# A change to a kernel

A Trainium2 kernel in raw Bass. Each change is traced through the code before it is run; then its result is given, and at the end why.

## The inputs

From the reference program:

~~~python
D_MODEL = 1024
BATCH = 1
SEQ = 512
DEPTH = 2
GRID_W = 64
CTX_LEN = 256
N_EVEN = (DEPTH + 1) // 2
N_ODD = DEPTH // 2
HEAD_DIM = 64
ATTN_HEADS = (D_MODEL // 2) // HEAD_DIM
ATTN_KV_HEADS = ATTN_HEADS // 4
ATTN_GROUP = ATTN_HEADS // ATTN_KV_HEADS
WINDOW = 128
ATTN_BLOCK = 128
ROPE_BASE = 10000.0
HGRN_EXPAND = 128
HGRN_WIDTH = D_MODEL // 2
HGRN_HEADS = HGRN_WIDTH // HGRN_EXPAND
HGRN_DK = HGRN_EXPAND
HGRN_DV = HGRN_EXPAND
CHUNK = 64
RET_HEADS = 4
RET_DK = D_MODEL // RET_HEADS
RET_DV = 2 * RET_DK
RET_BASE = 10000.0
FFN_HIDDEN = -(-8 * D_MODEL // (3 * 256)) * 256
A_Q = ATTN_HEADS * HEAD_DIM
A_KV = ATTN_KV_HEADS * HEAD_DIM
EVEN_PARTS = (('a_q', A_Q), ('a_k', A_KV), ('a_v', A_KV), ('b_q', HGRN_WIDTH), ('b_ff', HGRN_WIDTH),
              ('b_fb', HGRN_WIDTH), ('b_i', HGRN_WIDTH), ('b_g', HGRN_WIDTH))
EVEN_IN = A_Q + 2 * A_KV + 5 * HGRN_WIDTH
EVEN_OUT = A_Q + HGRN_HEADS * HGRN_DV
ODD_OUT = RET_HEADS * RET_DV
EPS = 1e-6
DEPTH_2 = 1
def setup_inputs(seed=0):
    out = dict(first_inputs(seed))
    for name, value in second_inputs(seed + 1).items():
        if name != "x":
            out[name + "_2"] = value
    return out
def setup_inputs(seed=0):
    import zlib
    import numpy as np
    out = dict(_drawn_inputs(seed))
    spreads = {}
    factors = {'norm_g': 4.55,
     'attn_qk_norm_g': 8.0,
     'attn_sink': 8.0,
     'hgrn_out_norm_g': 8.0,
     'hgrn_lb': 8.0,
     'norm_w_2': 7.304,
     'ada_b_2': 8.0,
     'a_log_2': 2.966,
     'dn_norm_w_2': 8.0,
     'final_norm_w_2': 2.786}
    for name, (base, spread) in spreads.items():
        noise = np.random.default_rng([zlib.crc32(name.encode()), seed]).standard_normal(out[name].shape)
        drawn = base * np.exp(spread * noise) if base else spread * noise
        out[name] = jnp.asarray(drawn.astype(out[name].dtype))
    for name, factor in factors.items():
        out[name] = (out[name] * factor).astype(out[name].dtype)
    return out
~~~

## The kernel

This version passes the check below. Parts that the changes do not touch are left out, as marked.

~~~python
from collections import namedtuple
from contextlib import ExitStack
import numpy as np
import concourse.bass as bass
from concourse import mybir
F32 = mybir.dt.float32
F32R = mybir.dt.float32r
U32 = mybir.dt.uint32
ALU = mybir.AluOpType
ACT = mybir.ActivationFunctionType
AX_X = mybir.AxisListType.X
P = 128
D = 1024
DC = D // P
# ... lines 15 to 19 left out
SLOT = 2048
# ... lines 21 to 24 left out
def constants():
# ... lines 26 to 53 left out
    out["restart"] = np.broadcast_to((np.arange(TOK) % 64 != 0).astype(f), (P, TOK)).copy()
# ... lines 55 to 109 left out
Tile = namedtuple("Tile", "job t kc words index units first_unit start")
Job = namedtuple("Job", "name x_hi x_lo units act dve ready", defaults=(None, None, None))
class Ring:
    def __init__(self, plan):
# ... lines 114 to 116 left out
        self.begun = False
# ... lines 118 to 120 left out
class Map:
    def __init__(self, first, end):
        self.free = [(first, end)]
    def take(self, size):
        for n, (a, b) in enumerate(self.free):
# ... lines 126 to 139 left out
        self.part = part
# ... lines 141 to 147 left out
def wait(eng, sem, count):
    if not isinstance(count, int) or count > 0:
        eng.wait_ge(sem, count)
def over_tiles(eng, n, body, peel=0, unrolled=False):
# ... lines 152 to 161 left out
    if pairs > first:
        with eng.Fori(first, pairs) as i:
# ... lines 164 to 167 left out
def program(nc, io):
# ... lines 169 to 175 left out
    with ExitStack() as top:
        def sem(name):
            return top.enter_context(nc.semaphore(name))
# ... lines 179 to 192 left out
        stage = sb(top, "stage", [P, 2, SLOT])
# ... lines 194 to 204 left out
        hi_ready = sem("weights_hi_ready")
        lo_ready = sem("weights_lo_ready")
# ... lines 207 to 209 left out
        def issue(sp, parity_of, t_expr, src, index, words):
            wait(sp, lo_ready, t_expr - 1)
            sp.dma_start(stage[:, parity_of, 0:words], src[bass.ds(index, 1)].rearrange("o p n -> p (o n)"))\
                .then_inc(w_landed[parity_of], 16)
        def issue_next(sp, upto_tile):
            while ring.issued < min(upto_tile, len(plan)):
                src, index, words = plan[ring.issued]
                issue(sp, ring.issued % 2, ring.issued, src, index, words)
                ring.issued += 1
        def issue_stage(sp, n):
            if ring.issued == ring.tile + 2 and n > 4:
                src, first, words = plan[ring.issued]
                base = ring.issued
                pairs = (n - 2) // 2
                with sp.Fori(0, pairs) as i:
                    for j in range(2):
                        issue(sp, (base + j) % 2, 2 * i + (base + j), src, 2 * i + (first + j), words)
                ring.issued += 2 * pairs
            issue_next(sp, ring.tile + n + 2)
        def landed(eng, t, parity):
# ... lines 230 to 232 left out
            if half is not None:
                eng.wait_ge(w_landed[slot], 16 * (first + half))
            else:
                eng.wait_ge(w_landed[slot], 8 * (t - parity) + 16 * first)
# ... lines 237 to 251 left out
        def linear(name, x_hi, x_lo, units, evac_act=None, evac_dve=None, source=None, ahead=False,
# ... lines 253 to 255 left out
            words = kc * nt
            units_of = units if callable(units) else lambda t: units
            U = len(units_of(0))
            c0 = ring.unit
            with ExitStack() as scope:
                if ring.buffers is None:
                    w_hi = sb(scope, f"{name}_w_hi", [P, 2, words], F32R)
                    w_lo = sb(scope, f"{name}_w_lo", [P, 2, words], F32R)
                else:
                    w_hi, w_lo = ring.buffers
                begun = ring.begun
                ring.begun = ahead
                next_words = ring.plan[ring.tile + n][2] if ahead else 0
                def slot_of(t_parity):
                    return (ring.tile + t_parity) % 2
                acc = psum(scope, f"{name}_acc", [P, 2, 2, 512])
                made = source(scope) if source else None
                def results(j):
                    return [acc[:, (c0 + j * U + u) % 2] for u in range(U)]
                def counts(t):
                    return lambda u: t * U + (c0 + u + 1)
                with stage_block() as block:
# ... lines 278 to 288 left out
                    def _(act):
                        def round_hi(t, j, size=words):
                            slot = landed(act, t, j)
                            if not isinstance(t, int) or t >= 2:
                                act.wait_ge(unit_done, (t - 1) * U + c0)
                            nc.scalar.copy(w_hi[:, slot, 0:size], stage[:, slot, 0:size]).then_inc(hi_ready, 1)
                        if not begun:
                            round_hi(0, 0)
                        if made:
                            made["act"](act)
                        def body(t, j, last):
                            if not last:
                                round_hi(t + 1, 1 - j)
                            elif ahead:
                                round_hi(n, n % 2, next_words)
# ... lines 304 to 309 left out
                    def _(pool):
                        def take_lo(t, j, size=words):
                            pool.wait_ge(hi_ready, t + (ring.split + 1))
                            if not isinstance(t, int) or t >= 2:
                                wait(pool, unit_done, (t - 1) * U + c0)
                            slot = slot_of(j)
                            nc.gpsimd.tensor_tensor(w_lo[:, slot, 0:size], stage[:, slot, 0:size],
                                                    w_hi[:, slot, 0:size].bitcast(F32), ALU.subtract)\
                                .then_inc(lo_ready, 1)
                        def body(t, j, last):
                            if not (begun and isinstance(t, int) and t == 0):
                                take_lo(t, j)
                        over_tiles(pool, n, body, peel=1 if begun else 0, unrolled=side is not None)
                        if ahead:
                            take_lo(n, n % 2, next_words)
                    @block.tensor
                    def _(pe):
                        if made and made["pe"]:
                            made["pe"](pe)
                        def body(t, j, last):
                            hi = w_hi[:, slot_of(j), 0:words].rearrange("p (k n) -> p k n", k=kc)
                            lo = w_lo[:, slot_of(j), 0:words].rearrange("p (k n) -> p k n", k=kc)
                            for u, unit in enumerate(units_of(t)):
                                out = acc[:, (c0 + j * U + u) % 2]
                                if not isinstance(t, int) or c0 + t * U + u >= 2:
                                    wait(pe, unit_free, t * U + (c0 + u - 1))
                                if u == 0:
                                    pe.wait_ge(hi_ready, t + (ring.split + 1))
                                for part in ("hi", "lo"):
                                    if part == "lo" and u == 0:
                                        pe.wait_ge(lo_ready, t + (ring.tile + 1))
                                    w = hi if part == "hi" else lo
                                    for k in range(kc):
                                        if made and made["ready"] and part == "hi" and u == 0 and isinstance(t, int) and t == 0:
                                            pe.wait_ge(made["ready"], made["first"] + k + 1)
                                        for xi, x in enumerate((x_hi, x_lo) if part == "hi" else (x_hi,)):
                                            begin = part == "hi" and k == 0 and xi == 0
                                            end = part == "lo" and k == kc - 1
                                            if unit[0] == "F":
                                                for b, (s, m) in enumerate(unit[2]):
                                                    mm = nc.tensor.matmul(out[0:min(P, nt), b, 0:m],
                                                                          w[:, k, unit[1]:unit[1] + min(P, nt)],
                                                                          x[:, k, s:s + m], start=begin, stop=end)
                                            else:
                                                mm = nc.tensor.matmul(out[:, 0, 0:unit[3]], x[:, k, unit[1]],
                                                                      w[:, k, unit[2]:unit[2] + unit[3]],
                                                                      start=begin, stop=end)
                                mm.then_inc(unit_done, 1)
                        over_tiles(pe, n, body, peel=1 if made else 0, unrolled=side is not None)
                    @block.vector
                    def _(dve):
                        if made:
                            made["dve"](dve)
                        def body(t, j, last):
                            if side is not None:
                                side["dve"](dve, t)
                            if evac_dve:
                                evac_dve(dve, t, j, counts(t), results(j))
                        if evac_dve or side is not None:
                            over_tiles(dve, n, body, unrolled=side is not None)
            ring.tile += n
            ring.split += n
            ring.unit += n * U
        def chain(jobs, acc, ahead=False):
            w_hi, w_lo = ring.buffers
            begun = ring.begun
            ring.begun = ahead
            tiles, starts, place = [], {}, 0
            for job in jobs:
                n, kc, nt = shapes[job.name]
                assert plan[ring.tile][0] is io["w_" + SHARED.get(job.name, (job.name, 0))[0]]
                starts[job.name] = []
                for t in range(n):
                    starts[job.name].append(place)
                    units = job.units(t) if callable(job.units) else job.units
                    tiles.append(Tile(job, t, kc, kc * nt, ring.tile, units, ring.unit, place))
                    place += 3 * kc * len(units)
                    ring.tile += 1
                    ring.unit += len(units)
                ring.split += n
            end = ring.tile
            following = plan[end][2] if ahead else 0
            def unit_end(w, u):
# ... lines 393 to 437 stand in the diff
                    hi = w_hi[:, w.index % 2, 0:w.words].rearrange("p (k n) -> p k n", k=kc)
                    lo = w_lo[:, w.index % 2, 0:w.words].rearrange("p (k n) -> p k n", k=kc)
                    x_hi, x_lo = w.job.x_hi, w.job.x_lo
                    place = w.start
                    for u, unit in enumerate(w.units):
                        out = acc[:, (w.first_unit + u) % 2, :]
                        yield place
                        pe.wait_ge(unit_free, w.first_unit + u - 1)
                        if u == 0:
                            pe.wait_ge(hi_ready, w.index + 1)
                        for part in ("hi", "lo"):
                            if part == "lo" and u == 0:
                                pe.wait_ge(lo_ready, w.index + 1)
                            weights = hi if part == "hi" else lo
                            for k in range(kc):
                                if w.job.ready and part == "hi" and u == 0 and w.t == 0:
                                    pe.wait_ge(w.job.ready[0], w.job.ready[1] + k + 1)
                                for xi, x in enumerate((x_hi, x_lo) if part == "hi" else (x_hi,)):
                                    begin = part == "hi" and k == 0 and xi == 0
                                    last = part == "lo" and k == kc - 1
                                    if unit[0] == "F":
                                        mm = nc.tensor.matmul(out[0:min(P, nt), 0:LAT],
                                                              weights[:, k, unit[1]:unit[1] + min(P, nt)],
                                                              x[:, k, :], start=begin, stop=last)
                                    else:
                                        mm = nc.tensor.matmul(out[:, 0:unit[3]], x[:, k, unit[1]],
                                                              weights[:, k, unit[2]:unit[2] + unit[3]],
                                                              start=begin, stop=last)
                                    if last:
                                        mm.then_inc(unit_done, 1)
                                    place += 1
                                    yield place
            return dict(sp=of_sp, act=of_act, dve=of_dve, pool=of_pool, pe=of_pe, starts=starts, end=place)
        def share_weight_buffers(scope):
            def drop():
                ring.buffers = None
            shared_scopes[0] += 1
            ring.buffers = [sb(scope, f"shared{shared_scopes[0]}_w_{part}", [P, 2, SLOT], F32R) for part in ("hi", "lo")]
            scope.callback(drop)
        shared_scopes = [0]
        ALL = [(0, LAT), (LAT, CTX)]
# ... lines 479 to 483 left out
        def norm_split(x_of, groups, hi, lo, inputs=(), scales=None, home=None):
# ... lines 485 to 489 left out
            def source(scope):
# ... lines 491 to 497 left out
                def of_act(act):
# ... lines 499 to 507 left out
                    for b, (s, m, _, _) in enumerate(groups):
# ... lines 509 to 517 left out
                def of_pe(pe):
                    for landed_sem, count in inputs:
                        pe.wait_ge(landed_sem, count)
                    for c in range(DC):
                        pe.wait_ge(S["squares"], done["squares"] + c + 1)
                        for b, (s, m, _, _) in enumerate(groups):
# ... lines 524 to 526 left out
                def of_dve(dve):
# ... lines 528 to 535 left out
                    def low(c):
                        dve.wait_ge(S["hi"], done["hi"] + c + 1)
                        for s, m, _, b in groups:
                            last = nc.vector.scalar_tensor_tensor(
                                lo[:, c, s:s + m], scaled[:, c % 2, s:s + m], b(c),
                                hi[:, c, s:s + m].bitcast(F32), ALU.add, ALU.subtract)
# ... lines 542 to 565 left out
        def cut(src, hi, lo, chunks):
            base = cut_done[0]
            cut_done[0] += chunks
            def source(scope):
                def of_act(act):
                    with act.Fori(0, chunks) as c:
                        nc.scalar.copy(hi[:, bass.ds(c, 1), :], src[:, bass.ds(c, 1), :]).then_inc(cut_sem["hi"], 1)
                def of_dve(dve):
                    with dve.Fori(0, chunks) as c:
                        dve.wait_ge(cut_sem["hi"], c + (base + 1))
                        nc.vector.tensor_tensor(lo[:, bass.ds(c, 1), :], src[:, bass.ds(c, 1), :],
                                                hi[:, bass.ds(c, 1), :].bitcast(F32), ALU.subtract)\
# ... lines 578 to 582 left out
        def feed_forward(layer, x_hi, x_lo, segs, residual, source, in_side=None, out_side=()):
# ... lines 584 to 586 left out
            for half in (0, 1):
                base = ffn_done[0]
                ffn_done[0] += HALF
                with ExitStack() as scope:
                    h_hi = sb(scope, f"ffn{layer}{half}_hi", [P, HALF, T], F32R)
                    h_lo = sb(scope, f"ffn{layer}{half}_lo", [P, HALF, T], F32R)
                    with ExitStack() as inner:
                        gate = sb(inner, f"ffn{layer}{half}_gate", [P, T])
                        hidden = sb(inner, f"ffn{layer}{half}_hidden", [P, T])
                        def evac_act(act, t, j, count, res):
                            act.wait_ge(unit_done, count(0))
                            for b, (s, m) in enumerate(segs):
# ... lines 599 to 601 left out
                            nc.scalar.copy(h_hi[:, bass.ds(t, 1), :], hidden[:].rearrange("p (o n) -> p o n", o=1))\
                                .then_inc(ffn_sem["hi"], 1)
                        def evac_dve(dve, t, j, count, res):
# ... lines 605 to 607 left out
                            for b, (s, m) in enumerate(segs):
# ... lines 609 to 612 left out
                            nc.vector.tensor_tensor(h_lo[:, bass.ds(t, 1), :],
                                                    hidden[:].rearrange("p (o n) -> p o n", o=1),
                                                    h_hi[:, bass.ds(t, 1), :].bitcast(F32), ALU.subtract)\
                                .then_inc(ffn_sem["lo"], 1)
                        linear(f"f{layer}i{half}", x_hi, x_lo, feature_units(segs), evac_act, evac_dve,
                               source if half == 0 else None, ahead=True, side=in_side(inner) if in_side and half == 0 else None)
                    with ExitStack() as inner:
                        side = out_side[half](inner) if out_side else None
                        linear(f"f{layer}o{half}", h_hi, h_lo, [("F", 0, segs)], None, residual, ahead=half == 0,
                               side=side)
            weights.close()
        def add_residual(segs, gates, per_tile):
            def evac(dve, t, j, count, res):
                for u in range(per_tile):
                    dve.wait_ge(unit_done, count(u))
                    for b, (s, m) in enumerate(segs):
                        c = t * per_tile + u
                        x = x_lat[:, bass.ds(c, 1), :] if s == 0 else x_ctx[0][:, bass.ds(c, 1), :]
                        x = x.rearrange("p o n -> p (o n)")
                        last = nc.vector.scalar_tensor_tensor(
                            x, res[u][:, b, 0:m], gates[b][:, bass.ds(c, 1)], x, ALU.mult, ALU.add)
                    last.then_inc(unit_free, 1)
            return evac
# ... lines 636 to 657 left out
        def modulation(tiles, conds, buffer, product):
            slots = buffer.shape[1]
            base, slot_base, conds_base = mod_begun["sums"], list(mod_begun["slots"]), mod_begun["conds"]
            mod_begun["sums"] += sum(len(whos) for _, _, whos in tiles)
            mod_begun["conds"] += 1
            for n in range(len(tiles)):
                mod_begun["slots"][n % slots] += 1
            def sums_before(n):
                return base + sum(len(whos) for _, _, whos in tiles[:n])
# ... lines 667 to 671 left out
            def load(sp, n):
                if n >= slots:
                    sp.wait_ge(mod_summed, sums_before(n - slots + 1))
                layer, m, _ = tiles[n]
                sp.dma_start(buffer[:, n % slots, :], io["w_mod"][48 * layer + m])\
                    .then_inc(slot_landed[n % slots], 16)
            def sum_up(dve, n):
                layer, m, whos = tiles[n]
# ... lines 680 to 682 left out
                for i, v in enumerate(whos):
# ... lines 684 to 711 left out
        BOTH = (0, 1)
# ... lines 713 to 735 left out
        def gates_and_next(scope):
            tiles = [t for c in range(DC) for t in ((0, 40 + c, BOTH), (1, c, BOTH), (1, DC + c, BOTH))]
            made = modulation(tiles, sb(scope, "conds_c", [P, 2, D])[:], sb(scope, "mod_slots_c", [P, 2, D]),
                              psum(scope, "mod_product_c", [P, D])[:])
            return made["spread"](0, len(tiles), DC, scale_mixer_1)
# ... lines 741 to 754 left out
        def copy_units(buf, first, per_tile=2, func=ACT.Identity):
            def evac(act, t, j, count, res):
                for u in range(per_tile):
                    act.wait_ge(unit_done, count(u))
                    width = buf.shape[2]
                    for b, s in enumerate(range(0, width, 512)):
                        m = min(512, width - s)
                        last = nc.scalar.activation(
                            buf[:, bass.ds(t * per_tile + (first + u), 1), s:s + m],
                            res[u][:, b:b + 1, 0:m], func)
                    last.then_inc(unit_free, 1)
            return evac
# ... lines 767 to 793 left out
        def attend(tag, blocks, heads, q_copies, out_copies, width, kb_max, cols_out, scale, lse=None):
# ... lines 795 to 797 left out
            with ExitStack() as scope:
# ... lines 799 to 811 left out
                def slot_of(h):
                    n = heads[h]["column"] // 64
                    return slice(n, n + 1)
                def before(i, h, lag):
                    return i * H + (H + max(h + 1 - lag, 0))
                def key_blocks(i, h):
                    return sum(k[1] for k in heads[h]["keys"](i)) // P
                with stage_block() as block:
                    @block.tensor
                    def _(pe):
                        def scores(i, h):
# ... lines 823 to 825 left out
                            for b, (_, m, rhs, _) in enumerate(heads[h]["keys"](i)):
# ... lines 827 to 836 left out
                        def mix_values(i, h):
# ... lines 838 to 842 left out
                            for b, v in enumerate(heads[h]["values"](i)):
# ... lines 844 to 870 left out
                    def _(dve):
                        def read_scores(i, h):
# ... lines 873 to 880 left out
                            for b, (s, m, _, mask) in enumerate(head["keys"](i)):
# ... lines 882 to 893 left out
                        with dve.Fori(0, blocks) as i:
# ... lines 895 to 905 left out
                            if lse is not None:
                                dve.wait_ge(S["log"], i + 2)
                                nc.vector.tensor_tensor(lse[:, bass.ds(i, 1), :].rearrange("p o h -> p (o h)"),
                                                        log_total[:], minus_max[:], ALU.subtract)\
                                    .then_inc(S["lse"], 1)
                    @block.scalar
                    def _(act):
# ... lines 913 to 918 left out
                        def copy_turned(i, h):
# ... lines 920 to 922 left out
                            nc.scalar.copy(probs[:, h % 2, 0:n], p_turned[:, 0:n]).then_inc(S["turned_read"], 1)
                        def copy_out(i):
                            act.wait_ge(S["out"], i + 1)
                            for dst, src in out_copies(i - 1, p_out):
                                last = nc.scalar.copy(dst, src)
                            last.then_inc(S["out_read"], 1)
                        def block_of_queries(i, first):
                            act.wait_ge(S["scores"], i * H + H)
                            for dst, src in q_copies(i):
                                last = nc.scalar.copy(dst, src)
# ... lines 933 to 970 left out
        def evac_akv(act, t, j, count, res):
            act.wait_ge(unit_done, count(0))
            nc.scalar.copy(qk[:, 4, 0:LAT], res[0][:, 0, :])
            nc.scalar.copy(qk[:, 4, LAT:TOK], res[0][:, 1, 0:CTX]).then_inc(unit_free, 1)
            for b in range(6):
                act.wait_ge(unit_done, count(1 + b))
                nc.scalar.copy(v_pad[:, b + 1 if b < 4 else b + 2, :], res[1 + b][:, 0, 0:P]).then_inc(unit_free, 1)
        linear("akv", n_hi, n_lo, [("F", 0, ALL)] + [("T", slice(b * P, (b + 1) * P), P, P) for b in range(6)],
               evac_akv, loads=[(axial[:], "axial", hn["tables"]), (rotT[:], "rotT", hn["tables"]),
                                (ones64[:], "ones64", hn["tables"]), (window[:], "window", window_ready)])
        with ExitStack() as scope:
# ... lines 982 to 988 left out
            with stage_block() as block:
# ... lines 990 to 1006 left out
                def _(act):
                    def copy_context(c):
                        act.wait_ge(hn["normed"], c + 1)
                        ctx = qk[:, c, LAT:TOK] if c < 4 else k_pad[:, 2 * P + LAT:2 * P + TOK]
                        nc.scalar.copy(ctx, unit[:, c % 2, LAT:TOK]).then_inc(hn["context"], 1)
# ... lines 1012 to 1069 left out
        with ExitStack() as scope:
# ... lines 1071 to 1079 left out
            def head_of(h, with_lat):
                g = h // 4
                half = slice(64 * g, 64 * g + 64)
# ... lines 1083 to 1109 left out
        def head_norm(tag, heads, per, width, out, gain=None, gate=None, within=False, each=None):
            S = counted_from(head_norm_sem, {})
            segs = [(s, min(512, width - s)) for s in range(0, width, 512)]
            def source(scope):
# ... lines 1114 to 1116 left out
                def of_act(act):
                    def root(h):
# ... lines 1119 to 1121 left out
                        for b, (s, m) in enumerate(segs):
# ... lines 1123 to 1135 left out
                def of_pe(pe):
                    for h in range(heads):
                        if h >= 2:
                            pe.wait_ge(S["root"], h - 1)
                        for j in range(per):
                            n = h * per + j
                            pe.wait_ge(S["squares"], n + 1)
                            for b, (s, m) in enumerate(segs):
# ... lines 1144 to 1193 left out
        linear("bq", n_hi, n_lo, feature_units(ALL), copy_units(q_silu, 0, func=ACT.Silu), ahead=True,
               side=mixer_mod["spread"](0, 6, 2))
        linear("bg", n_hi, n_lo, feature_units(ALL), copy_units(g_silu, 0, func=ACT.Silu), ahead=True,
               side=mixer_mod["spread"](6, 6, 2))
        linear("bf", n_hi, n_lo, feature_units(ALL), copy_units(keep, 0, func=ACT.Sigmoid), ahead=True,
               side=mixer_mod["spread"](12, 12, 4, scale_ffn))
        def token_units(blocks, nt=256):
            return [("T", slice(b * P, (b + 1) * P), 0, nt) for b in range(blocks)]
        def copy_token_units(buf, blocks, first=0):
            def evac(act, t, j, count, res):
                for b in range(blocks):
                    act.wait_ge(unit_done, count(b))
                    nc.scalar.copy(buf[:, first + b, bass.ds(t * 256, 256)], res[b][:, 0, 0:256]).then_inc(unit_free, 1)
            return evac
# ... lines 1208 to 1218 left out
        with ExitStack() as scope:
# ... lines 1220 to 1240 left out
            with stage_block() as block:
# ... lines 1242 to 1246 left out
                def _(dve):
# ... lines 1248 to 1250 left out
                    nc.vector.tensor_tensor(bound[:, 1, :], a, bound[:, 0, :], ALU.subtract)
                    nc.vector.tensor_tensor(bound[:, 2, :], b, bound[:, 0, :], ALU.subtract).then_inc(gs["top"], 1)
# ... lines 1253 to 1261 left out
                    def exponents(n):
# ... lines 1263 to 1266 left out
                        way = slice(None, None, 1 if d == 0 else -1)
# ... lines 1268 to 1273 left out
                        nc.vector.tensor_tensor(by_chunk(q_ref[:, x, :]), by_chunk(cum), at_chunk(cum, REF[d]),
                                                ALU.subtract)
                        nc.vector.tensor_tensor(by_chunk(k_end[:, x, :]), at_chunk(cum, LAST[d]), by_chunk(cum),
                                                ALU.subtract).then_inc(gs["dist"], 1)
# ... lines 1278 to 1283 left out
                    def mask_scores(n):
# ... lines 1285 to 1287 left out
                        for odd in range(2):
                            part = slice(64 * odd, 64 * odd + 64)
# ... lines 1290 to 1294 left out
                    def chain_states(n):
                        d = n % 2
                        dve.wait_ge(gs["kv"], n + 1)
                        for link, (a, b) in enumerate(zip(ORDER[d], ORDER[d][1:])):
# ... lines 1299 to 1320 left out
                def _(act):
# ... lines 1322 to 1338 left out
                    def copy_turned(n):
                        act.wait_ge(gs["turned"], n + 1)
                        wait(act, gs["kv"], n)
                        for odd in range(2):
                            part = slice(64 * odd, 64 * odd + 64)
                            last = nc.scalar.copy(k_end_tok[part, odd:CH:2, :],
                                                  p_turned[part, 0:TOK].rearrange("p (c n) -> p c n", n=P))
                        last.then_inc(gs["turned_read"], 1)
                    def copy_out(h):
                        act.wait_ge(gs["out"], h + 1)
                        nc.scalar.copy(mixed_0[:, 4 + h, :], p_out[:, 0:TOK]).then_inc(gs["out_read"], 1)
# ... lines 1350 to 1372 left out
                def _(pe):
# ... lines 1374 to 1380 left out
                    def score(n):
# ... lines 1382 to 1384 left out
                        for c in range(CH):
                            for half in range(2):
                                key = c * 64 + 32 * half
                                first, width = (0, 64) if half == d else (32 * half, 32)
                                part, col = slice(key % P, key % P + 32), (c // 2) * 64 + first
# ... lines 1390 to 1401 left out
                    def sum_out(h, half):
# ... lines 1403 to 1406 left out
                        for b in range(3 * half, 3 * half + 3):
# ... lines 1408 to 1411 left out
                            for c in (2 * b, 2 * b + 1):
                                tok = slice(c * 64, c * 64 + 64)
# ... lines 1414 to 1450 left out
        with ExitStack() as scope:
# ... lines 1452 to 1455 left out
            linear("ckv0", c_hi, c_lo, feature_units([(0, CTX)]), copy_units(k_ctx1, 0), source=norm_c, ahead=True)
# ... lines 1457 to 1467 left out
        with ExitStack() as scope:
# ... lines 1469 to 1475 left out
            def evac_rope(dve, t, j, count, res):
# ... lines 1477 to 1483 left out
                nc.vector.tensor_tensor(qk_ret[:, bass.ds(2 * t, 1), :].rearrange("p o n -> p (o n)"),
                                        part[:, 0, :], part[:, 3, :], ALU.subtract)
                nc.vector.tensor_tensor(qk_ret[:, bass.ds(2 * t + 1, 1), :].rearrange("p o n -> p (o n)"),
                                        part[:, 2, :], part[:, 1, :], ALU.add).then_inc(rope_turned, 1)
            linear("rqk", n1_hi, n1_lo, feature_units(ONLY_LAT), None, evac_rope, norm_d, ahead=True)
# ... lines 1489 to 1494 left out
        with ExitStack() as scope:
# ... lines 1496 to 1499 left out
            with stage_block() as block:
# ... lines 1501 to 1543 left out
                def _(act):
                    for h in range(RET_H):
                        act.wait_ge(rs["mixed"], (h + 1) * KB)
                        for e in range(4):
                            last = nc.scalar.copy(ret_out(h, e), p_mixed[:, e, :])
# ... lines 1549 to 1553 left out
        def gate_linear(name, x_hi, x_lo, buf, func, other=None, ahead=False, source=None):
# ... lines 1555 to 1557 left out
            with ExitStack() as scope:
# ... lines 1559 to 1576 left out
                linear(name, x_hi, x_lo, feature_units(ONLY_LAT), evac_act, evac_dve, source, ahead)
        weights = ExitStack()
        share_weight_buffers(weights)
        gate_linear("rg", n1_hi, n1_lo, qk_ret, ACT.Silu, ahead=True, source=ret_norm)
# ... lines 1581 to 1608 left out
        ba = sb(dn, "dn_beta_a", [P, NB, 16])
        upper = sb(dn, "upper", [P, P])
        levels = sb(dn, "levels", [P, 7, P])
        beta = sb(dn, "dn_beta", [P, NB, DN_H])
        g_tok = sb(dn, "dn_g", [P, NB, DN_H])
        g_cum = sb(dn, "dn_g_cum", [P, NB, DN_H])
        a_in = sb(dn, "dn_a_in", [P, NB, DN_H])
        a_abs = sb(dn, "dn_a_abs", [P, NB, DN_H])
        rate = sb(dn, "dn_rate", [P, DN_H])
        row_of = sb(dn, "delta_row_of", [P, 6, 8])
        roots = sb(dn, "delta_roots", [8, LAT])
        def two_of(name, shape):
            return [sb(dn, f"delta_{name}_{a}", shape) for a in range(2)]
        last_col, end_col, bg_col = (two_of(n, [P, NB]) for n in ("last_col", "end_col", "bg_col"))
        k_end_t = two_of("k_end", [P, LAT])
        (q_unit, k_unit, grow, low, high, k_beta, v_beta, join, inv, inv_t, half_t) = (
            two_of(n, [P, LAT]) for n in ("q_unit", "k_unit", "grow", "low", "high", "k_beta",
                                         "v_beta", "join", "inv", "inv_t", "half_t"))
        fresh = low
        state2 = two_of("state", [P, P])
        acc2 = psum(dn, "two_acc", [P, 2, 512])
        banks = [[psum(dn, f"delta_p{a}{b}", [P, LAT]) for b in range(3)] for a in range(2)]
        dc = {k: sem("dn_" + k) for k in ("rows", "turned", "columns", "tables", "softplus", "g", "cum",
                                          "ready", "gate", "gate_read")}
        d = {k: sem("delta_" + k) for k in (
            "squares", "sums", "roots", "rstd", "unit", "spread", "last", "distances", "exps", "grown", "bg",
            "norms", "turned", "tokens", "grams", "kq", "masked", "lower", "eye", "join", "half", "half_read", "step",
            "next", "solved", "solved_read", "seen", "written", "fresh", "stored", "out", "out_read", "y_norms",
            "y_scaled", "y_done")}
        norm_f = norm_split(
            x_only, [(0, LAT, lambda c: scale_2[:, c:c + 1], lambda c: ada[:, c:c + 1])], t_hi, t_lo,
            home=(nc.alloc_sbuf_tensor_at("norm_f_squares", [P, 2, LAT], F32, offset=places["delta_high_0"]),
                  nc.alloc_sbuf_tensor_at("norm_f_rstd", [P, LAT], F32, offset=places["delta_join_0"]),
                  banks[0][0][:].rearrange("p (o n) -> p o n", o=1)))(dn)
        def conv_unit(pair):
            def evac(dve, t, u, done, out):
                n = 6 * pair + 2 * t + u
                first = SMALL["conv"][0] + 4 * (2 * (pair + 4 * t) + u)
                def tap(k):
                    return small[:, first + k:first + k + 1]
                dve.wait_ge(unit_done, done)
# ... lines 1650 to 1655 stand in the diff
                dve.wait_ge(conv_sem, 4 * n + 4)
                dve.wait_ge(unit_free, done - 1)
                dve.sem_inc(unit_free, 1)
            return evac
        def silu_unit(pair):
            def evac(act, t, u, done, out):
                n = 6 * pair + 2 * t + u
                act.wait_ge(conv_sem, 4 * n + 4)
                if pair >= 2:
                    act.wait_ge(d["turned"], 2 * (pair - 1))
                    act.wait_ge(d["unit"], 2 * (pair - 1))
                nc.scalar.activation(qkv[pair % 2][:, 2 * t + u, :], conv[:, n % 2, :], ACT.Silu).then_inc(silu_sem, 1)
            return evac
        def z_unit(pair):
            def evac(act, t, u, done, out):
                act.wait_ge(unit_done, done)
                wait(act, dc["gate_read"], 2 * (pair - 1) + u + 1)
                nc.scalar.activation(z_gate[:, u, :], out, ACT.Silu).then_inc(dc["gate"], 1)
                act.wait_ge(dc["gate"], 2 * pair + u + 1)
                act.wait_ge(unit_free, done - 1)
                act.sem_inc(unit_free, 1)
            return evac
        def t_gate_unit(act, t, u, done, out):
            act.wait_ge(unit_done, done)
            if t == 0 and u == 0:
                act.wait_ge(d["turned"], 6)
                act.wait_ge(d["unit"], 6)
            nc.scalar.activation(t_gate[:, 2 * t + u, :], out, ACT.Silu).then_inc(unit_free, 1)
        def ba_unit(act, t, u, done, out):
            act.wait_ge(unit_done, done)
            nc.scalar.copy(ba_rows[:], out[0:2 * DN_H, :]).then_inc(dc["rows"], 1)
            act.wait_ge(dc["rows"], 1)
            act.sem_inc(unit_free, 1)
        LAT_UNITS = feature_units(ONLY_LAT)
        jobs = [Job("dba", t_hi, t_lo, [("F", 0, ONLY_LAT)], act=ba_unit, ready=(norm_f["ready"], norm_f["first"])),
                Job("dqkv0", t_hi, t_lo, LAT_UNITS, act=silu_unit(0), dve=conv_unit(0))]
        for pair in range(3):
            jobs += [Job(f"dqkv{pair + 1}", t_hi, t_lo, LAT_UNITS, act=silu_unit(pair + 1), dve=conv_unit(pair + 1)),
                     Job(f"dz{pair}", t_hi, t_lo, LAT_UNITS, act=z_unit(pair))]
        jobs += [Job("dz3", t_hi, t_lo, LAT_UNITS, act=z_unit(3)), Job("tz", t_hi, t_lo, LAT_UNITS, act=t_gate_unit)]
        line = chain(jobs, acc2, ahead=True)
        STEPS = [("spread", 10), ("sums", 6), ("norms", 24), ("turned", 12), ("grams", 12), ("kq", 8), ("y_norms", 4),
                 ("half0", 10)]
        for m in range(1, 7):
            STEPS += [(f"half{m}", 5), (f"full{m}", 5)]
        STEPS += [("solved", 6), ("written0", 8)]
        for c in range(1, NB):
            STEPS += [(f"seen{c}", 6), (f"written{c}", 5)]
        weight, total_weight = {}, 0
        for step, w in STEPS:
            total_weight += w
            weight[step] = total_weight
        LAST = 40
        span = (line["end"] - LAST - 24 - 144) / 4
        def place(pair, step):
            if pair < 4:
                return 24 + 144 + span * (pair + weight[step] / total_weight)
            return line["end"] - LAST + {"sums": 12, "y_norms": 36}[step]
# ... lines 1714 to 1727 left out
        with stage_block() as block:
# ... lines 1729 to 1736 left out
            def _(act):
# ... lines 1738 to 1750 left out
                def finish(pair):
                    for a in range(2):
                        act.wait_ge(d["out"], 2 * pair + a + 1)
                        nc.scalar.activation(half_t[a][:], banks[a][2][:], ACT.Square)
                        nc.scalar.copy(y_a[:, 2 * pair + a, :], banks[a][2][:]).then_inc(d["out_read"], 1)
                for p in range(DN_H // 2):
# ... lines 1757 to 1772 left out
                    for m in range(1, 7):
                        more.upto(place(p, f"half{m}"))
                        for a in range(2):
                            act.wait_ge(d["half"], 14 * p + 2 * m + a + 1)
                            nc.scalar.copy(half_t[a][:], banks[a][0][:]).then_inc(d["half_read"], 1)
                    more.upto(place(p, "solved"))
                    for a in range(2):
                        act.wait_ge(d["solved"], 2 * p + a + 1)
                        nc.scalar.copy(half_t[a][:], banks[a][0][:])
                        nc.scalar.copy(join[a][:], banks[a][1][:]).then_inc(d["solved_read"], 1)
# ... lines 1783 to 1789 left out
            def _(dve):
# ... lines 1791 to 1817 left out
                for p in range(DN_H // 2):
                    more.upto(place(p, "spread"))
                    for a in range(2):
                        h, spread = 2 * p + a, banks[a][2]
                        dve.wait_ge(d["spread"], h + 1)
                        nc.vector.tensor_copy(last_col[a][:], spread[:, P - 1:LAT:P]).then_inc(d["last"], 1)
                        for c in range(NB):
                            nc.vector.tensor_scalar(ch(low[a], c), ch(spread, c), g_cum[:, c, h:h + 1], 0.0,
                                                    ALU.subtract, ALU.max)
                            nc.vector.tensor_scalar(ch(high[a], c), ch(spread, c), g_cum[:, c, h:h + 1], 0.0,
                                                    ALU.subtract, ALU.min)
                        dve.wait_ge(d["last"], h + 1)
                        nc.vector.tensor_tensor(end_col[a][:], last_col[a][:], g_cum[:, :, h], ALU.subtract)\
# ... lines 1831 to 1865 left out
                    for m in range(7):
                        more.upto(place(p, f"full{m}" if m else "half0"))
                        for a in range(2):
# ... lines 1869 to 1871 left out
                            else:
                                dve.wait_ge(d["step"], 12 * p + 2 * (m - 1) + a + 1)
                            if m < 6:
                                nc.vector.tensor_tensor(inv[a][:], inv[a][:], banks[a][1][:] if m else join[a][:],
                                                        ALU.subtract)
                            nc.vector.tensor_tensor(inv_t[a][:], inv_t[a][:], banks[a][2 if m else 0][:], ALU.subtract)\
                                .then_inc(d["next"], 1)
                    for c in range(NB):
                        more.upto(place(p, f"seen{c}" if c else "solved"))
                        for a in range(2):
                            if c:
                                dve.wait_ge(d["seen"], 6 * p + 2 * (c - 1) + a + 1)
                                nc.vector.tensor_tensor(ch(fresh[a], c), ch(half_t[a], c), banks[a][0][:, 0:P], ALU.subtract)\
# ... lines 1885 to 1932 left out
            def _(pe):
# ... lines 1934 to 1946 left out
                def sums(p):
# ... lines 1948 to 1951 left out
                    for n, (j, squares) in enumerate(rows):
# ... lines 1953 to 1967 left out
                def full_step(p, m, a):
# ... lines 1969 to 1974 left out
                    mm.then_inc(d["step"], 1)
# ... lines 1976 to 2068 left out
        with ExitStack() as scope:
# ... lines 2070 to 2072 left out
            linear("pa", m_hi, m_lo, feature_units(ONLY_LAT), copy_units(y_a, 0), source=delta_cut, ahead=True)
# ... lines 2074 to 2095 left out
        def evac_tqk(act, t, j, count, res):
            for u in range(2):
                act.wait_ge(unit_done, count(u))
                nc.scalar.copy(qk_t[:, bass.ds(2 * t + u, 1), P:P + LAT], res[u][:, 0:1, :]).then_inc(unit_free, 1)
        def value_units(t):
            return [("T", slice(b * P, (b + 1) * P) if t == 0 else slice(b, LAT, 4), 0, 256) for b in range(4)]
        weights = ExitStack()
        share_weight_buffers(weights)
        linear("tqk", t_hi, t_lo, feature_units(ONLY_LAT), evac_tqk, ahead=True)
# ... lines 2105 to 2108 left out
        def dilated_head(h):
            g, c = h // 4, h // 2
            cols64 = slice(64 * h, 64 * h + 64)
# ... lines 2112 to 2120 left out
        def dilated_queries(i):
            copies = []
            for half in range(2):
                part = slice(64 * half, 64 * half + 64)
# ... lines 2125 to 2135 left out
        with ExitStack() as scope:
# ... lines 2137 to 2143 left out
            with stage_block() as block:
# ... lines 2145 to 2166 left out
                def _(dve):
# ... lines 2168 to 2177 left out
                    nc.vector.tensor_tensor(logs[:], logs[:], over_groups(top_log[:]), ALU.subtract)\
# ... lines 2179 to 2201 left out
        with ExitStack() as scope:
# ... lines 2203 to 2205 left out
            linear("pb", m_hi, m_lo, feature_units(ONLY_LAT), copy_units(y_proj, 0), source=dilated_cut, ahead=True)
        gate_linear("gb", t_hi, t_lo, y_proj, ACT.Sigmoid, y_a, ahead=True)
# ... lines 2208 to 2240 left out
def layout(inp):
# ... lines 2242 to 2248 left out
    def tiles(w, nt=256):
# ... lines 2250 to 2270 left out
    out["w_aq"], out["w_akv"] = tiles(wq), tiles(w[:, 512:768])
    out["w_bq"], out["w_bf"] = tiles(w[:, 768:1280]), tiles(w[:, 1280:2304])
    out["w_bi"], out["w_bg"] = tiles(w[:, 2304:2816]), tiles(w[:, 2816:3328])
    w = f["even_w_out"][0]
    wa = w[0:512].reshape(2, 4, 64, D).transpose(1, 0, 2, 3).reshape(512, D)
    out["w_eo"] = tiles(np.concatenate([wa, w[512:]], axis=0))
    for layer in (0, 1):
# ... lines 2278 to 2280 left out
        for half in (0, 1):
            out[f"w_f{layer}i{half}"] = w[half * HALF:(half + 1) * HALF]
            out[f"w_f{layer}o{half}"] = tiles(wo[half], P)
    w = f["odd_w_in"][0]
    out["w_rqk"], out["w_rv"] = tiles(w[:, 0:2048]), tiles(w[:, 2048:4096])
    wg = w[:, 4096:].reshape(D, RET_H, 2, 256).transpose(0, 2, 1, 3).reshape(D, 2048)
    out["w_rg"] = tiles(wg)
    wo = f["odd_w_out"][0].reshape(RET_H, 2, 256, D).transpose(1, 0, 2, 3).reshape(2048, D)
    out["w_ro"] = tiles(wo, P)
    w = f["w_in_2"][0]
    qkv_tiles = [pair + 4 * part for pair in range(4) for part in range(3)]
    out["w_dqkv"] = tiles(w[:, 0:3072])[qkv_tiles]
    out["w_dz"], out["w_dba"] = tiles(w[:, 3072:4096]), tiles(w[:, 4096:4112], 16)
    out["w_tqk"], out["w_tv"], out["w_tz"] = tiles(w[:, 4112:5648]), tiles(w[:, 5648:6416]), tiles(w[:, 6416:7184])
    out["w_ga"], out["w_gb"] = tiles(w[:, 7184:8208]), tiles(w[:, 8208:9232])
    out["w_pa"], out["w_pb"], out["w_wo"] = tiles(f["w_proj_a_2"][0]), tiles(f["w_proj_b_2"][0]), tiles(f["w_out_2"][0])
    return out
def kernel(**inputs):
    import concourse.bacc as bacc
    from concourse.bass_utils import run_bass_kernel_spmd
# ... lines 2301 to 2308 left out
~~~

## The check

Each version is built for the chip and then run in the instruction-level simulator with its race detector on. The run must end, and the outputs must be finite and agree with the reference within bounds. A version can fail by a data race, a semaphore race, a deadlock, NaN or inf, wrong values, a read of memory that it has not written, or a refusal by the build. The simulator fills memory that was never written with NaN and refuses most reads of bytes that still belong to an earlier tile.

## Change 1, to the kernel above

~~~diff
--- before.py
+++ after.py
@@ -393,45 +393,53 @@
                 return w.start + 3 * w.kc * (u + 1)
             def of_sp(sp):
                 issue_next(sp, min(end + 2, len(plan)))
-            def round_hi(act, index, words, units_before):
+            def parts_of(words, n):
+                return [slice(words * i // n, words * (i + 1) // n) for i in range(n if words > 512 else 1)]
+            def round_hi(act, index, words, units_before, start):
                 act.wait_ge(w_landed[index % 2], 16 * (index // 2 + 1))
                 act.wait_ge(unit_done, units_before)
-                nc.scalar.copy(w_hi[:, index % 2, 0:words], stage[:, index % 2, 0:words]).then_inc(hi_ready, 1)
-            def take_lo(pool, index, words, units_before):
+                for i, part in enumerate(parts_of(words, 2)):
+                    yield start + 4 * i
+                    last = nc.scalar.copy(w_hi[:, index % 2, part], stage[:, index % 2, part])
+                last.then_inc(hi_ready, 1)
+            def take_lo(pool, index, words, units_before, start):
                 pool.wait_ge(hi_ready, index + 1)
                 pool.wait_ge(unit_done, units_before)
-                nc.gpsimd.tensor_tensor(w_lo[:, index % 2, 0:words], stage[:, index % 2, 0:words],
-                                        w_hi[:, index % 2, 0:words].bitcast(F32), ALU.subtract).then_inc(lo_ready, 1)
+                for i, part in enumerate(parts_of(words, 4)):
+                    yield start + 7 * i
+                    last = nc.gpsimd.tensor_tensor(w_lo[:, index % 2, part], stage[:, index % 2, part],
+                                                   w_hi[:, index % 2, part].bitcast(F32), ALU.subtract)
+                last.then_inc(lo_ready, 1)
+            def next_tile(i):
+                if i < 0:
+                    return tiles[0].index, tiles[0].words, tiles[0].first_unit, -1
+                w = tiles[i]
+                return w.index + 1, tiles[i + 1].words if i + 1 < len(tiles) else following, w.first_unit, w.start
+            def to_split():
+                return range(0 if begun else -1, len(tiles) if ahead else len(tiles) - 1)
+            def evac(of, eng, w, u):
+                steps = of(eng, w.t, u, w.first_unit + u + 1, acc[:, (w.first_unit + u) % 2, :])
+                for step in steps or ():
+                    yield unit_end(w, u) + step
             def of_act(act):
-                yield -1
-                if not begun:
-                    round_hi(act, tiles[0].index, tiles[0].words, tiles[0].first_unit)
-                for i, w in enumerate(tiles):
-                    yield w.start
-                    if i + 1 < len(tiles):
-                        round_hi(act, w.index + 1, tiles[i + 1].words, w.first_unit)
-                    elif ahead:
-                        round_hi(act, w.index + 1, following, w.first_unit)
-                    for u in range(len(w.units)):
-                        if w.job.act:
-                            yield unit_end(w, u)
-                            w.job.act(act, w.t, u, w.first_unit + u + 1, acc[:, (w.first_unit + u) % 2, :])
+                for i in range(-1, len(tiles)):
+                    if i in to_split():
+                        yield tiles[i].start if i >= 0 else -1
+                        yield from round_hi(act, *next_tile(i))
+                    if i >= 0 and tiles[i].job.act:
+                        for u in range(len(tiles[i].units)):
+                            yield unit_end(tiles[i], u)
+                            yield from evac(tiles[i].job.act, act, tiles[i], u)
             def of_dve(dve):
                 for w in tiles:
                     for u in range(len(w.units)):
                         if w.job.dve:
                             yield unit_end(w, u)
-                            w.job.dve(dve, w.t, u, w.first_unit + u + 1, acc[:, (w.first_unit + u) % 2, :])
+                            yield from evac(w.job.dve, dve, w, u)
             def of_pool(pool):
-                yield -1
-                if not begun:
-                    take_lo(pool, tiles[0].index, tiles[0].words, tiles[0].first_unit)
-                for i, w in enumerate(tiles):
-                    yield w.start
-                    if i + 1 < len(tiles):
-                        take_lo(pool, w.index + 1, tiles[i + 1].words, w.first_unit)
-                    elif ahead:
-                        take_lo(pool, w.index + 1, following, w.first_unit)
+                for i in to_split():
+                    yield tiles[i].start + 6 if i >= 0 else -1
+                    yield from take_lo(pool, *next_tile(i))
             def of_pe(pe):
                 for w in tiles:
                     kc, nt = w.kc, w.words // w.kc
@@ -1650,6 +1658,7 @@
                 wait(dve, silu_sem, n - 1)
                 nc.vector.tensor_scalar(conv[:, n % 2, :], out, tap(3), None, ALU.mult).then_inc(conv_sem, 1)
                 for lag in (1, 2, 3):
+                    yield 3 * lag
                     dve.wait_ge(conv_sem, 4 * n + lag)
                     nc.vector.scalar_tensor_tensor(conv[:, n % 2, lag:], out[:, 0:LAT - lag], tap(3 - lag),
                                                    conv[:, n % 2, lag:], ALU.mult, ALU.add).then_inc(conv_sem, 1)
~~~

### Trace

1. Hunks in order.
   - `parts_of`: new helper; cuts `0:words` into n slices when `words > 512`.
   - `round_hi`: a generator on ScalarE. It makes two copies from `stage` to `w_hi`, yielding `start + 4*i` before each; only the last adds 1 to `hi_ready`.
   - `take_lo`: a generator on GpSimd. It makes four subtractions into `w_lo`, yielding `start + 7*i`; the last adds 1 to `lo_ready`.
   - `next_tile`, `to_split`: replace the inline choice of the next tile. `evac`: drives an evacuation that may yield steps, at `unit_end + step`.
   - `of_act`, `of_dve`, `of_pool`: rewritten on these; the pool starts 6 places later.
   - `conv_unit`: gains `yield 3 * lag` before each of its three later taps (`conv`, `conv_sem`).

2. Slices. For words = 2048, n = 2 gives 0:1024 and 1024:2048; n = 4 gives 512 each, ending at 2048. For `dba`, words = 8 * 16 = 128, which gives the single slice 0:128. No gap and no overlap, and the dtypes and memories are those of the old operands.

3. Does one increment on the last piece cover the earlier pieces? The Trainium skill's GPSIMD page says that core k takes the next instruction only after its share of the last one, and that an instruction completes when all eight cores are done, so the fourth subtraction's completion implies the first three. The PSUM page calls the ScalarE queue strict FIFO, and `evac_akv` has the same shape of two copies with one increment. The pieces write disjoint columns and none reads another piece's output. Closed.

4. Indices. `to_split()` begins at -1 unless `begun`; `next_tile(-1)` gives tile 0 and its `first_unit`. For i = 0 it gives index + 1, the words of tile 1, and `first_unit` of tile 0, as before. For the last i it gives `following`, only if `ahead`. The number of increments per tile remains 1. Closed.

5. `conv_unit` is now a generator function. Is its body still run? `steps = of(...)` followed by `for step in steps or ()` iterates it to its end, including `dve.sem_inc(unit_free, 1)`. `silu_unit`, `z_unit`, `ba_unit` and `t_gate_unit` contain no yield, so they run at the call and return None. Closed.

6. The new places alter which of the main program's instructions fall between the taps. The weave is `more.upto(place(...))`, used on ScalarE and VectorE alike; its body is left out, and its name and the yields say that it advances the chain's stream up to the given place. The scale: `dba` 24 places, each 256-wide tile 2 units of 3 * 8 = 24, thus 48. With three tiles per `dqkv`, one per `dz` and three for `tz`, the end is 24 + 144 + 3*(144 + 48) + 48 + 144 = 936. `span` = (936 - 40 - 24 - 144)/4 = 182.

7. Cumulative weights, with NB = 4 (LAT 512 in blocks of 128): spread 10, sums 16, norms 40, turned 52, grams 64, kq 72, y_norms 76, half0 86, half1 91, full1 96, and so on by 5 to half5 131, full5 136, full6 146; then solved 152, written0 160 and three times 11, in total 193. One unit of weight is 182/193 = 0.943 places. For pair 0: half2 263.2, full2 268.0, half3 272.7, full3 277.4, half5 291.5, full5 296.2.

8. Convolution units of `dqkv1` end at 192, 216, 240, 264, 288, 312. Each now occupies VectorE at end, end + 3, end + 6 and end + 9, whereas `silu_unit` is still emitted on ScalarE at end and begins with `act.wait_ge(conv_sem, 4 * n + 4)`, which only the last tap satisfies. Can VectorE have, before that last tap, a wait that needs ScalarE work queued after the silu?

9. Unit ending at 264: the taps run to 273. VectorE meets full2 at 268.0, which needs ScalarE's half2 copy at 263.2, queued before the silu at 264. ScalarE's half3 is at 272.7, but its consumer full3 is at 277.4, after the last tap. This unit closes.

10. Unit ending at 288 (t = 2, u = 0, pair 1): n = 6 + 4 = 10. ScalarE runs `more.upto(291.5)` before the half5 copy, so its queue is: silu waiting for `conv_sem` >= 44, then the wait on `d["half"]`, then the copy to `half_t` with `half_read`. VectorE runs the first tap at 288 (41), then taps at 291 (42) and 294 (43). Then `more.upto(296.2)` for full5 stops short of 297, so the full5 block comes next: `dve.wait_ge(d["step"], 12*0 + 2*4 + a + 1)`, which is 9 for a = 0. The increment to 44 stands behind it.

11. Who brings `step` to 9? `full_step(p, m, a)` ends in `mm.then_inc(d["step"], 1)`; m = 1 gives 1 and 2, m = 5 gives 9 and 10. Its operand lines are left out; the ScalarE copy into `half_t` counted by `half_read` between the `half` and `step` products is what the printed names show it consuming. So `step` 9 needs the half5 copy on ScalarE, that copy is behind the silu, the silu needs `conv_sem` 44, and that tap is behind the wait for `step` 9. Both queues are in order, so the cycle has no way out. Earlier, all four taps sat at 288, ahead of full5.

12. Another place: pair 1 has half1 at 350 + 85.8 = 435.8 and full1 at 440.5. The `dqkv2` unit ending at 432 has its last tap at 441. The same cycle appears there, so the fault does not hang on one rounding.

13. Weighing. The split copies and subtractions close by per-engine order. The cycle between ScalarE and VectorE depends only on emission order, so it arises on every schedule; it rests on the unprinted `upto` and on the unprinted wait of `full_step` on `half_read`. No earlier data or semaphore fault was found. The forecast is that the run stops for ever in the first pair of the delta rule, near half5.

Verdict before the run: it deadlocks (chance of passing: 10 in 100).

### Result

The version read memory that it had not written, or went out of bounds.

~~~text
RuntimeError: Attempt to read data for sbuf tensor shared7_w_hi_14498 (id: 144) accessed memory that's potentially conflicting with
  - ffn11_hi_13734 (line 185, 
~~~

## Trying a fix

A read of `shared7_w_hi_14498` met bytes still owned by `ffn11_hi_13734`, so they were never written; the message is cut there. Step 2 misjudges `parts_of`: at or below 512 words only `range` falls back to 1, while both slice bounds still divide by `n`. For `dba`, `words` = 8 * 16 = 128, giving 0:64 in `round_hi` and 0:32 in `take_lo`; the matmuls read all 128. One piece count must serve range and divisor, which mends both callers. Behind this stands the cycle of steps 10 and 11: `silu_unit` needs the same delay as the last tap, 9. As it can end at the next tile's start, `round_hi` behind it then shifts to 9, so the pool's 6 must become 9 too.

~~~diff
--- before.py
+++ after.py
@@ -395,5 +395,6 @@
                 issue_next(sp, min(end + 2, len(plan)))
             def parts_of(words, n):
-                return [slice(words * i // n, words * (i + 1) // n) for i in range(n if words > 512 else 1)]
+                n = n if words > 512 else 1
+                return [slice(words * i // n, words * (i + 1) // n) for i in range(n)]
             def round_hi(act, index, words, units_before, start):
                 act.wait_ge(w_landed[index % 2], 16 * (index // 2 + 1))
@@ -439,5 +440,5 @@
             def of_pool(pool):
                 for i in to_split():
-                    yield tiles[i].start + 6 if i >= 0 else -1
+                    yield tiles[i].start + 9 if i >= 0 else -1
                     yield from take_lo(pool, *next_tile(i))
             def of_pe(pe):
@@ -1670,4 +1671,5 @@
             def evac(act, t, u, done, out):
                 n = 6 * pair + 2 * t + u
+                yield 9
                 act.wait_ge(conv_sem, 4 * n + 4)
                 if pair >= 2:
~~~

With 128 words both halves of the split now cover 0:128, and 2048 words keep their two and four pieces. Silu and last tap share one place, so a main step falls before both or after both, which breaks the cycle. The new risk is the first pair: its last silu moves from 168 to 177, just short of `spread` at about 177.4. An unprinted reader placed earlier could still wait for ever. No space is added; a pass is likely. Chance of passing: 80 in 100.

The patched version passed the check.

The run confirms that the patched version, which was not run on a chip, passes; the slice change cures the fault. The silu delay and the pool's 9 were not tested alone and rest on the unprinted `upto`. "must become 9 too" is not shown: no printed line gives the pool other work that would close a cycle at 6. That move gives up spacing: `start + 7` now lies before the pool's first place, so two pieces go out together. Behind a silu at `start + 9`, the two copies of `round_hi` at `start` and `start + 4` lose their spacing in the same way.

## Why change 1 failed

The deciding rule is the check's: most reads of bytes that still belong to an earlier tile are refused, this one among them. The `hi_ready` increment vouches only for the columns that were copied, and `0:w.words` is what the TensorE loop reads. The k = 4 hi matmul, at columns 64:80, is the likely reader. Before the change `0:words` was copied whole. A chip would be harmed too: by the code, leftover bytes would act as weights for half of the contraction in the hi part, and for three quarters of it in the lo part, where only 0:32 of `w_lo` is written.

The trace in hindsight. Step 2 went wrong: "For `dba`, words = 8 * 16 = 128, which gives the single slice 0:128." The size is right, but the slice was assumed from the intent of `else 1`; i = 0 was never put into the bounds. Its "No gap" holds for 2048 but not for 128, where the end of the range is left out. Step 13's "The split copies and subtractions close by per-engine order" falls with it, since order does not supply columns that no piece covers, and so does its "No earlier data or semaphore fault was found": `dba` is the chain's first job, before any convolution unit.

The cycle of steps 10 to 12 was not run; the failing version stopped before it could show. Its arithmetic recounts, so it is likely a second, later fault. In the patched version `yield 9` puts that silu at 288 + 9 = 297, behind the half5 copy at 291.5, so the copy no longer waits for the last tap.

To carry over. When a copy is cut into pieces with a special case for small sizes, evaluate the slice bounds at the smallest size the callers pass, and compare the last end with the range that the consumer reads.
